# Expert MLP phase restaged: the down projection of one expert is interleaved with the up projections of the next, with weight-stream order, buffer counts and hooks reworked

A Trainium2 kernel in Tile, reviewed for correctness before it was run.

## The reference

~~~python
import math
import jax
import jax.numpy as jnp
from jax import lax
import numpy as np
D_MODEL = 1024
BATCH = 1
SEQ = 256
DEPTH = 2
N_MIXERS = 2
CONV_WIDTH = 3
N_HEADS = 8
HEAD_DIM = 64
V_DIM = 2 * HEAD_DIM
ROPE_THETA = 500000.0
ROT_DIM = HEAD_DIM // 4
Q_BLOCK = 128
D_FF = 2816
N_EXPERTS = 8
TOP_K = 2
D_FF_EXPERT = 3584
RMS_EPS = 1e-6
N_CONV_LAYERS = (DEPTH + 1) // 2
N_ATTN_LAYERS = DEPTH // 2
kernel_name = 'hybrid_shortconv_diffattn_moe_encoder'
def rmsnorm(x, g):
    xf = x.astype(jnp.float32)
    y = xf * lax.rsqrt(jnp.mean(xf * xf, axis=-1, keepdims=True) + RMS_EPS)
    return (y * g.astype(jnp.float32)).astype(x.dtype)
def swiglu(h, w1, w3, w2):
    return (jax.nn.silu(h @ w1) * (h @ w3)) @ w2
def short_conv_mixer(h, w_in, conv_w, w_out):
    S = h.shape[1]
    b_gate, c_gate, v = jnp.split(h @ w_in, 3, axis=-1)
    u = c_gate * v
    pad = CONV_WIDTH // 2
    up = jnp.pad(u, ((0, 0), (pad, pad), (0, 0)))
    conv = sum(up[:, j:j + S] * conv_w[j] for j in range(CONV_WIDTH))
    return (b_gate * conv) @ w_out
def rope_partial(t, cos, sin):
    half = ROT_DIM // 2
    t1 = t[..., :half]
    t2 = t[..., half:ROT_DIM]
    return jnp.concatenate([t1 * cos - t2 * sin, t2 * cos + t1 * sin, t[..., ROT_DIM:]], axis=-1)
def diff_attention(h, positions, w_in, q_norm, k_norm, lam_q1, lam_k1, lam_q2, lam_k2, subln, w_out, lambda_init):
    Bsz, S, _ = h.shape
    q, k, v = jnp.split(h @ w_in, 3, axis=-1)
    q = rmsnorm(q.reshape(Bsz, S, N_HEADS, 2, HEAD_DIM), q_norm)
    k = rmsnorm(k.reshape(Bsz, S, N_HEADS, 2, HEAD_DIM), k_norm)
    v = v.reshape(Bsz, S, N_HEADS, V_DIM)
    inv_freq = ROPE_THETA ** (-jnp.arange(0, ROT_DIM, 2, dtype=jnp.float32) / ROT_DIM)
    ang = positions.astype(jnp.float32)[..., None] * inv_freq
    cos = jnp.cos(ang)[:, :, None, None, :].astype(h.dtype)
    sin = jnp.sin(ang)[:, :, None, None, :].astype(h.dtype)
    q = rope_partial(q, cos, sin) * (HEAD_DIM ** -0.5)
    k = rope_partial(k, cos, sin)
    lam = (jnp.exp(jnp.sum(lam_q1.astype(jnp.float32) * lam_k1.astype(jnp.float32)))
           - jnp.exp(jnp.sum(lam_q2.astype(jnp.float32) * lam_k2.astype(jnp.float32)))
           + lambda_init)
    n_blk = S // Q_BLOCK
    qb = q.reshape(Bsz, n_blk, Q_BLOCK, N_HEADS, 2, HEAD_DIM).transpose(1, 0, 2, 3, 4, 5)
    def block(q_blk):
        s = jnp.einsum('bqhcd,bkhcd->bhcqk', q_blk, k).astype(jnp.float32)
        p = jax.nn.softmax(s, axis=-1)
        a = p[:, :, 0] - lam * p[:, :, 1]
        return jnp.einsum('bhqk,bkhe->bqhe', a.astype(v.dtype), v)
    o = lax.map(block, qb)
    o = o.transpose(1, 0, 2, 3, 4).reshape(Bsz, S, N_HEADS, V_DIM)
    o = rmsnorm(o, subln) * (1.0 - lambda_init)
    return o.reshape(Bsz, S, N_HEADS * V_DIM) @ w_out
def moe_swiglu(h, router, w1, w3, w2):
    Bsz, S, D = h.shape
    t = h.reshape(Bsz * S, D)
    logits = (t @ router).astype(jnp.float32)
    top_v, top_i = lax.top_k(logits, TOP_K)
    gates = jax.nn.softmax(top_v, axis=-1)
    combine = jnp.sum(jax.nn.one_hot(top_i, N_EXPERTS, dtype=jnp.float32) * gates[..., None], axis=1)
    out = jnp.zeros_like(t)
    for e in range(N_EXPERTS):
        out = out + combine[:, e:e + 1].astype(t.dtype) * swiglu(t, w1[e], w3[e], w2[e])
    return out.reshape(Bsz, S, D)
def setup_inputs(seed: int = 0) -> dict:
    key = jax.random.key(seed)
    ks = iter(jax.random.split(key, 32))
    D = D_MODEL
    QKV = 2 * N_HEADS * HEAD_DIM * 2 + N_HEADS * V_DIM
    def nrm(shape, scale):
        return jax.random.normal(next(ks), shape, jnp.float32) * scale
    def gain(shape):
        return 1.0 + 0.05 * jax.random.normal(next(ks), shape, jnp.float32)
    return {
        'x': jax.random.normal(next(ks), (BATCH, SEQ, D), jnp.float32),
        'positions': jnp.broadcast_to(jnp.arange(SEQ, dtype=jnp.int32), (BATCH, SEQ)),
        'norm_mix': gain((DEPTH, D)),
        'norm_ffn': gain((DEPTH, D)),
        'conv_in': nrm((N_CONV_LAYERS, D, 3 * D), D ** -0.5),
        'conv_w': nrm((N_CONV_LAYERS, CONV_WIDTH, D), CONV_WIDTH ** -0.5),
        'conv_out': nrm((N_CONV_LAYERS, D, D), D ** -0.5),
        'attn_in': nrm((N_ATTN_LAYERS, D, QKV), D ** -0.5),
        'q_norm': gain((N_ATTN_LAYERS, HEAD_DIM)),
        'k_norm': gain((N_ATTN_LAYERS, HEAD_DIM)),
        'lam_q1': nrm((N_ATTN_LAYERS, HEAD_DIM), 0.1),
        'lam_k1': nrm((N_ATTN_LAYERS, HEAD_DIM), 0.1),
        'lam_q2': nrm((N_ATTN_LAYERS, HEAD_DIM), 0.1),
        'lam_k2': nrm((N_ATTN_LAYERS, HEAD_DIM), 0.1),
        'subln': gain((N_ATTN_LAYERS, V_DIM)),
        'attn_out': nrm((N_ATTN_LAYERS, N_HEADS * V_DIM, D), (N_HEADS * V_DIM) ** -0.5),
        'ffn_w1': nrm((N_CONV_LAYERS, D, D_FF), D ** -0.5),
        'ffn_w3': nrm((N_CONV_LAYERS, D, D_FF), D ** -0.5),
        'ffn_w2': nrm((N_CONV_LAYERS, D_FF, D), D_FF ** -0.5),
        'router': nrm((N_ATTN_LAYERS, D, N_EXPERTS), D ** -0.5),
        'moe_w1': nrm((N_ATTN_LAYERS, N_EXPERTS, D, D_FF_EXPERT), D ** -0.5),
        'moe_w3': nrm((N_ATTN_LAYERS, N_EXPERTS, D, D_FF_EXPERT), D ** -0.5),
        'moe_w2': nrm((N_ATTN_LAYERS, N_EXPERTS, D_FF_EXPERT, D), D_FF_EXPERT ** -0.5),
    }
def reference(x, positions, norm_mix, norm_ffn, conv_in, conv_w, conv_out, attn_in, q_norm, k_norm,
              lam_q1, lam_k1, lam_q2, lam_k2, subln, attn_out, ffn_w1, ffn_w3, ffn_w2,
              router, moe_w1, moe_w3, moe_w2):
    for i in range(DEPTH):
        j = i // N_MIXERS
        h = rmsnorm(x, norm_mix[i])
        if i % N_MIXERS == 0:
            x = x + short_conv_mixer(h, conv_in[j], conv_w[j], conv_out[j])
        else:
            lambda_init = 0.8 - 0.6 * math.exp(-0.3 * i)
            x = x + diff_attention(h, positions, attn_in[j], q_norm[j], k_norm[j], lam_q1[j], lam_k1[j],
                                   lam_q2[j], lam_k2[j], subln[j], attn_out[j], lambda_init)
        h = rmsnorm(x, norm_ffn[i])
        f = i // 2
        if i % 2 == 0:
            x = x + swiglu(h, ffn_w1[f], ffn_w3[f], ffn_w2[f])
        else:
            x = x + moe_swiglu(h, router[f], moe_w1[f], moe_w3[f], moe_w2[f])
    return x
_drawn_inputs = setup_inputs
def setup_inputs(seed=0):
    import zlib
    import numpy as np
    out = dict(_drawn_inputs(seed))
    spreads = {}
    factors = {'lam_q1': 3.224, 'lam_k1': 8.0, 'lam_q2': 2.744, 'lam_k2': 5.128}
    for name, (base, spread) in spreads.items():
        noise = np.random.default_rng([zlib.crc32(name.encode()), seed]).standard_normal(out[name].shape)
        drawn = base * np.exp(spread * noise) if base else spread * noise
        out[name] = jnp.asarray(drawn.astype(out[name].dtype))
    for name, factor in factors.items():
        out[name] = (out[name] * factor).astype(out[name].dtype)
    return out
~~~

## The kernel before

This version passed the check below.

Parts that the change does not touch are left out, as marked.

~~~python
import math
from contextlib import ExitStack
import numpy as np
import concourse.bass as bass
import concourse.tile as tile
from concourse import mybir
from concourse.bass import ds
from concourse._compat import with_exitstack
F32 = mybir.dt.float32
F32R = mybir.dt.float32r
I32 = mybir.dt.int32
BF16 = mybir.dt.bfloat16
AF = mybir.ActivationFunctionType
OP = mybir.AluOpType
AX = mybir.AxisListType
ET = mybir.EngineType
PSUM = bass.MemoryType.PSUM
P = 128
D = 1024
KD = D // P
NT = 256
NB = NT // P
DFF = 2816
KF = DFF // P
NE = 8
DFE = 3584
KE = DFE // P
NH = 8
HD = 64
ROT = 16
THETA = 500000.0
EPS = 1e-6
LAMBDA_INIT = 0.8 - 0.6 * math.exp(-0.3 * 1)
UNIT = 2048
RAW = 8
SPL = 4
GB = 3
HB = 1
NARROW = 64
ORDER = (0, 7, 1, 6, 2, 5, 3, 4)
WIDE = 4
def _round12(v):
    m, e = math.frexp(v)
# ... lines 44 to 56 left out
def kernel_body(ctx: ExitStack, tc: tile.TileContext, x_in, positions, norm_mix, norm_ffn, conv_in,
                       conv_w, conv_out, attn_in, q_norm, k_norm, lam_q1, lam_k1, lam_q2, lam_k2, subln,
                       attn_out, ffn_w1, ffn_w3, ffn_w2, router, moe_w1, moe_w3, moe_w2, out):
    nc = tc.nc
    V, S, T = nc.vector, nc.scalar, nc.tensor
    const = ctx.enter_context(tc.tile_pool(name="const", bufs=1))
    small = ctx.enter_context(tc.tile_pool(name="small", bufs=2))
    rawp = ctx.enter_context(tc.tile_pool(name="raw", bufs=RAW))
    splp = ctx.enter_context(tc.tile_pool(name="spl", bufs=SPL))
    work = ctx.enter_context(tc.tile_pool(name="work", bufs=2))
    psum = ctx.enter_context(tc.tile_pool(name="psum", bufs=4, space=PSUM))
    def mm_bank(name="mm"):
        return psum.tile([P, 512], F32, name=name, tag="mm", bufs=4)
    def yd_bank(name="yd"):
        return psum.tile([P, 512], F32, name=name, tag="yd", bufs=2)
    def tp_bank(name="tp"):
        return psum.tile([P, 512], F32, name=name, tag="tp", bufs=2)
# ... lines 74 to 77 left out
    def split(hi, lo, src):
        S.activation(hi, src, AF.Copy)
        V.tensor_tensor(lo, src, hi.bitcast(F32), op=OP.subtract)
    class Stream:
        def __init__(self, units, whole=0):
            self.units = units
            self.whole = whole
            self.raw = {}
            self.spl = {}
# ... lines 87 to 89 left out
        def dma_to(self, j):
            while self.nd <= min(j, len(self.units) - 1):
                src, nk, nf = self.units[self.nd]
                src = src()
                r = rawp.tile([P, UNIT], F32, name="raw", tag="raw")
                rv = r[:, :nk * nf].rearrange("p (k f) -> p k f", k=nk)
                parts = 2 if self.nd == len(self.units) - 1 else 1
                for i in range(parts):
                    k = slice(i * nk // parts, (i + 1) * nk // parts)
                    nc.sync.dma_start(rv[:, k], src[:, k])
                self.raw[self.nd] = r
                self.nd += 1
        def split_to(self, j):
            while self.ns <= min(j, len(self.units) - 1):
                i = self.ns
                self.dma_to(i)
                _, nk, nf = self.units[i]
                n = nk * nf
                r = self.raw.pop(i)
                hi = splp.tile([P, UNIT], F32R, name="whi", tag="whi")
                lo = splp.tile([P, UNIT], F32R, name="wlo", tag="wlo")
                step = n if i >= self.whole else n // 2
                for c in range(0, n, step):
                    split(hi[:, c:c + step], lo[:, c:c + step], r[:, c:c + step])
                self.spl[i] = [t[:, :n].rearrange("p (k f) -> p k f", k=nk) for t in (hi, lo)]
                self.ns += 1
                self.dma_to(i + RAW)
        def get(self, i):
            self.split_to(i)
            return self.spl[i]
        def release(self, ahead=SPL):
            self.spl.pop(self.done)
            self.done += 1
            self.split_to(self.done - 1 + ahead)
    def cols(w, c0, cw, k0, nk):
        def src():
            a = w() if callable(w) else w
            return a[k0 * P:(k0 + nk) * P, c0:c0 + cw].rearrange("(k p) f -> p k f", p=P)
        return (src, nk, cw)
    def down_units(w, k0, k1):
        return [cols(w, 0, D, k, 2) for k in range(k0, k1, 2)]
    ci, co = conv_in[0], conv_out[0]
    f1, f3, f2 = ffn_w1[0], ffn_w3[0], ffn_w2[0]
    ai, ao = attn_in[0], attn_out[0]
    units = []
    for j in range(4):
        for part in (1, 2, 0):
            units.append(cols(ci, part * D + j * 256, 256, 0, KD))
    units += down_units(co, 0, KD)
    FCH = [(c0, min(512, DFF - c0)) for c0 in range(0, DFF, 512)]
    FPARTS = [(0, 3), (3, len(FCH))]
    for n0, n1 in FPARTS:
        for c0, cw in FCH[n0:n1]:
            nk = min(KD, UNIT // cw)
            for w in (f1, f3):
                for k0 in range(0, KD, nk):
                    units.append(cols(w, c0, cw, k0, nk))
        units += down_units(f2, 4 * n0, min(4 * n1, KF))
    for c0 in (0, 1024, 2048, 512, 1536, 2560):
        for k0 in (0, 4):
            units.append(cols(ai, c0, 512, k0, 4))
    units += down_units(ao, 0, KD)
    ECH = DFE // 512
    def expert_units(w1, w3, w2):
        us = []
        for n in range(ECH):
            for w in (w1, w3):
                for k0 in (0, 4):
                    us.append(cols(w, n * 512, 512, k0, 4))
            if n >= 1:
                us += down_units(w2, 4 * n - 4, 4 * n)
        return us + down_units(w2, KE - 4, KE)
    chosen = {}
    def expert_of(i):
        if i not in chosen:
            chosen[i] = nc.values_load(chosen["tile"][0:1, i:i + 1], engines=[ET.SP], min_val=0, max_val=NE - 1)
        return chosen[i]
    def weights_of(w, i):
        return lambda: w[0, ds(expert_of(i), 1)].rearrange("o k f -> (o k) f")
    n_static = len(units)
    units += expert_units(moe_w1[0, 0], moe_w3[0, 0], moe_w2[0, 0])
    for i in range(1, NE):
        units += expert_units(*(weights_of(w, i) for w in (moe_w1, moe_w3, moe_w2)))
    st = Stream(units, n_static)
    x = const.tile([P, NB, D], F32)
    xf = x_in.rearrange("o (b p) d -> (o b) p d", p=P)
    outf = out.rearrange("o (b p) d -> (o b) p d", p=P)
    gains = {}
    def load_gain(key, ap, row, eng=nc.gpsimd):
        g = work.tile([P, D], F32, name="gain", tag="gain", bufs=1)
# ... lines 180 to 182 left out
    hp = phases.enter_context(tc.tile_pool(name="hp", bufs=1))
    ph1 = ctx.enter_context(ExitStack())
    p1 = ph1.enter_context(tc.tile_pool(name="p1", bufs=1))
    p1s = ph1.enter_context(tc.tile_pool(name="p1s", bufs=1))
    jp = p1.tile([P, P], I32)
    nc.gpsimd.iota(jp, pattern=[[1, P]], base=0, channel_multiplier=-1)
    ident = const.tile([P, P], F32)
# ... lines 190 to 192 left out
    load_gain("conv", norm_mix, 0, nc.sync)
    st.dma_to(4)
    rows = p1.tile([24, P], F32)
    nc.sync.dma_start(rows, conv_w.rearrange("o l (k p) -> (o l k) p", p=P))
    posi = p1s.tile([P, NB], I32)
    nc.sync.dma_start(posi, positions.rearrange("o (b p) -> p (o b)", p=P))
    rows2 = p1.tile([3 + KD, P], F32)
# ... lines 200 to 202 left out
    nc.sync.dma_start(rows2[2:3, :], subln)
    nc.sync.dma_start(rows2[3:3 + KD, :], norm_ffn[1:2].rearrange("l (k p) -> (l k) p", p=P))
    grot = p1s.tile([P, 2, ROT], F32)
    lams = p1.tile([P, 4, HD], F32)
# ... lines 207 to 210 left out
    rsb = p1s.tile([P, KD, NE], F32)
    nc.sync.dma_start(rsb, router[0].rearrange("(k p) e -> p k e", p=P))
    st.dma_to(RAW - 1)
    warm = const.tile([P, 1], F32)
    V.memset(warm, 0.0)
    S.activation(warm, warm, AF.Silu)
    slot1 = const.tile([P, P], F32)
    nc.gpsimd.iota(slot1, pattern=[[1, P]], base=1, channel_multiplier=0, allow_small_or_imprecise_dtypes=True)
    jme = p1s.tile([P, NE, NE], F32)
    nc.gpsimd.iota(jme, pattern=[[-1, NE], [1, NE]], base=0, channel_multiplier=0,
                   allow_small_or_imprecise_dtypes=True)
    lower = const.tile([P, NE, NE], F32)
    tri = const.tile([P, P], BF16)
    ones = const.tile([P, P], BF16)
    def rsqrt(m, n, out=None):
        def t_(name, dt=F32):
            return small.tile([P, n], dt, name=name, tag=f"{name}{n}")
# ... lines 228 to 230 left out
        def times(out, a, c, y):
            if n == 1:
                V.scalar_tensor_tensor(out, a, c, y, op0=OP.mult if c is m else OP.add, op1=OP.mult)
            elif c is m:
                V.tensor_tensor(out, a, m, op=OP.mult)
                V.tensor_tensor(out, out, y, op=OP.mult)
            else:
                V.scalar_tensor_tensor(out, a, c, y, op0=OP.add, op1=OP.mult)
        r, p, q, y1 = t_("rt"), t_("rp"), t_("rq"), t_("rz")
# ... lines 240 to 242 left out
        times(y1, q, 1.875, y)
        r, p, y2 = t_("rt"), t_("rp"), t_("ry2") if out is None else out
        times(r, y1, m, y1)
        V.tensor_scalar(p, r, -0.5, 1.5, op0=OP.mult, op1=OP.add)
# ... lines 247 to 252 left out
    def norm_begin():
        return work.tile([P, D], F32, name="y", tag="y"), small.tile([P, 2], F32, name="ss", tag="ss")
    def rstd_of(ss, out=None):
        m = small.tile([P, 1], F32, name="ms", tag="ms")
# ... lines 257 to 272 left out
    def norm_T(b, hh, hl):
        for q in range(2):
            c = slice(4 * q, 4 * q + 4)
            split(hh[:, c, tok(b)], hl[:, c, tok(b)], transpose4(ys[b], 4 * q))
    def proj(outs, xt, w, tsl, first, last, c0=0, cw=None):
        hi, lo = w
        cw = cw or hi.shape[2] // len(outs)
        nk = hi.shape[1]
        for kk in range(nk):
            *xs, c = xt(kk)
            a = xs[0][:, c, tsl]
            passes = [(a, hi), (a, lo)] + [(x[:, c, tsl], hi) for x in xs[1:]]
            for j, (l, m) in enumerate(passes):
                for i, o in enumerate(outs):
                    T.matmul(o, lhsT=l, rhs=m[:, kk, c0 + i * cw:c0 + (i + 1) * cw], start=first and kk + j == 0,
                             stop=last and kk == nk - 1 and j == len(passes) - 1)
    def whole(xs, k0=0):
        return lambda k: (*xs, k0 + k)
    def chunked(tiles, k0):
        return lambda k: (*tiles[(k0 + k) // 4], (k0 + k) % 4)
    def order(n, lead_in, lead_out):
        lead_out = min(lead_out, n - lead_in)
# ... lines 295 to 300 left out
    def add_x(b, banks, halves=(0, 1)):
        for i in halves:
            bank = banks[i]
            added = V.tensor_tensor(x[:, b, i * 512:(i + 1) * 512], bank, x[:, b, i * 512:(i + 1) * 512], op=OP.add)
        return added
    class Down:
        def __init__(self, u0, nu, xt):
            self.u0, self.nu, self.xt = u0, nu, xt
            self.banks = {}
        def step(self, b, i):
            if i == 0:
                f = yd_bank if b == 0 else mm_bank
                self.banks[b] = [f("yd0"), f("yd1")]
            proj(self.banks[b], self.xt(2 * i), st.get(self.u0 + i), tok(b), i == 0, i == self.nu - 1)
            if i == self.nu - 1:
                add_x(b, self.banks[b])
            if b == NB - 1:
                st.release()
        def last(self, b, n, then=lambda half: None, hold=False):
            for half in range(2):
                for i in range(self.nu - n, self.nu):
                    proj([self.banks[b][half]], self.xt(2 * i), st.get(self.u0 + i), tok(b), i == 0,
                         i == self.nu - 1, half * 512, 512)
                    if half == 1 and b == NB - 1 and i < self.nu - 1 and not hold:
                        st.release()
                add_x(b, self.banks[b], (half,))
                then(half)
            if b == NB - 1 and not hold:
                st.release()
    def hpair():
        return (hp.tile([P, KD, NT], F32R, name="hh", tag="hh"), hp.tile([P, KD, NT], F32R, name="hl", tag="hl"))
# ... lines 332 to 337 left out
    with ph1:
# ... lines 339 to 341 left out
        for b in range(NB):
            norm_T(b, hh, hl)
        st.split_to(SPL - 1)
        load_gain("ffn", norm_ffn, 0)
        tpc = tp_bank()
        T.transpose(tpc[:, 0:24], rows, ident[:24, :24])
        cw_col = const.tile([P, 24], F32)
        V.tensor_copy(cw_col, tpc[:, 0:24])
        def gtile():
            return (p1.tile([P, 4, NT], F32R, name="gh", tag="gh", bufs=GB),
                    p1.tile([P, 4, NT], F32R, name="gl", tag="gl", bufs=GB))
        def cproj(u):
            parts = st.get(u)
            bank = mm_bank()
            for m in range(2):
                o = bank[:, m * NT:(m + 1) * NT]
                for k in range(KD):
                    hi, lo = parts
# ... lines 360 to 367 left out
        for j in range(4):
            pc = cproj(3 * j)
            csb = work.tile([P, 512], F32, name="csb", tag="w0")
# ... lines 371 to 373 left out
            u = work.tile([P, 2, NT], F32, name="u", tag="w1")
            V.tensor_tensor(u.rearrange("p m t -> p (m t)"), pv, csb, op=OP.mult)
            cv = work.tile([P, 2, NT], F32, name="cv", tag="w1")
# ... lines 377 to 383 left out
            z = work.tile([P, 2, NT], F32, name="z", tag="w0")
# ... lines 385 to 407 left out
        for part, (n0, n1) in enumerate(FPARTS):
# ... lines 409 to 413 left out
            def ffn_unit(b, i):
# ... lines 415 to 424 left out
                if which == 1:
                    s1b[b] = work.tile([P, 512], F32, name="s1", tag="w0")
                    S.activation(s1b[b][:, :cw], o, AF.Silu)
                    return
                g = work.tile([P, 512], F32, name="g", tag="w1")
# ... lines 430 to 457 left out
    with ExitStack() as ph:
        p2 = ph.enter_context(tc.tile_pool(name="p2", bufs=1))
        qT = p2.tile([P, NH, NT], F32, name="qT")
        kT = p2.tile([P, NH, NT], F32, name="kT", tag="kT")
# ... lines 462 to 464 left out
        def qk_unit(b, i):
# ... lines 466 to 474 left out
            if name == "v":
                if j == 0:
                    vt[b] = work.tile([P, D], F32, name="vt", tag="y")
                S.activation(vt[b][:, j * 512:(j + 1) * 512], bank, AF.Copy)
                return
            if (name, b) == ("q", 0):
                ssd[j] = small.tile([P, 32], F32, name="ss32", tag="ss32")
            t = p2.tile([P, 8, HD], F32, name="qkn", tag="t2k", bufs=6)
            S.activation(t.rearrange("p a d -> p (a d)"), bank, AF.Copy)
            sq = work.tile([P, 8, HD], F32, name="sq", tag="w0")
# ... lines 485 to 488 left out
        def qk_norm(j):
            m = small.tile([P, 32], F32, name="m32", tag="m32")
            V.tensor_scalar(m, ssd[j], EPS, None, op0=OP.add)
            rstd = rsqrt(m, 32)
            H = ROT // 2
            for b in range(NB):
                for nm, o, (c, s) in (("q", 16 * b, rope_q), ("k", 16 * b + 8, rope_k)):
                    t = qkn[b, nm, j]
                    V.tensor_tensor(t, t, rstd[:, o:o + 8].unsqueeze(2).to_broadcast([P, 8, HD]), op=OP.mult)
                    rr = work.tile([P, 2, 8, ROT], F32, name="rot", tag="w0")
# ... lines 499 to 513 left out
        def scores(i):
            b, h = steps[i]
            nmx = small.tile([P, 2], F32, name="nmx", tag="nmx")
            p = p2.tile([P, 2, NT], F32, name="p", tag="t2k", bufs=6)
            sm = small.tile([P, 2], F32, name="sm", tag="sm", bufs=4)
            sc = [mm_bank("sc")[:, :NT], yd_bank("sc")[:, :NT]]
            for c in range(2):
                r = slice(c * HD, (c + 1) * HD)
# ... lines 522 to 526 left out
        def weigh(i):
            p, sm = pr.pop(i)
            r = small.tile([P, 2], F32, name="r", tag="r", bufs=4)
            V.reciprocal(r, sm)
            w = small.tile([P, 1], F32, name="w", tag="w")
# ... lines 532 to 535 left out
        def weights_T(i):
            a, r = an.pop(i)
            tp = tp_bank()
            for kb in range(NB):
                T.transpose(tp[:, kb * P:(kb + 1) * P], a[:, kb * P:(kb + 1) * P], ident)
            aT = work.tile([P, NT], F32, name="aT", tag="w0")
            S.activation(aT, tp[:, :NT], AF.Copy)
            av[i] = (aT, r, tp)
        def attend(i):
            b, h = steps[i]
            aT, r, tp = av.pop(i)
            o = tp[:, NT:2 * NT]
            for kb in range(NB):
# ... lines 549 to 551 left out
            if h % 4 == 0:
                osb[b, c] = work.tile([P, 4, P], F32, name="osb", tag="w1")
                oss[b, c] = small.tile([P, 4], F32, name="os", tag="os")
            ob = osb[b, c]
            S.activation(ob[:, h % 4, :], o[:, :P], AF.Copy, scale=r[:, 0:1])
            S.activation(o[:, P:2 * P], ob[:, h % 4, :], AF.Square, accum_out=oss[b, c][:, h % 4:h % 4 + 1])
            if h % 4 == 3:
                m = small.tile([P, 4], F32, name="m4", tag="m4")
# ... lines 560 to 562 left out
        def o_T(b, q):
            tv = transpose4(osb.pop((b, q)).rearrange("p c e -> p (c e)"))
            o = oh[:, 4 * q:4 * q + 4, tok(b)]
            S.activation(o, tv, AF.Copy, scale=gsub)
            V.scalar_tensor_tensor(ol[:, 4 * q:4 * q + 4, tok(b)], tv, gsub, o.bitcast(F32), op0=OP.mult,
                                   op1=OP.subtract)
# ... lines 569 to 590 left out
        for j, (b, i) in enumerate(order(5, 0, 0)):
# ... lines 592 to 598 left out
            if j == 9:
                qk_T(1, 1)
        u0 += 12
        oh, ol = hpair()
        o_T(0, 0)
        down = Down(u0, 4, lambda k0: whole((oh, ol), k0))
        for i in range(6, 16):
            step(i)
# ... lines 607 to 616 left out
        rstdm = const.tile([P, NB], F32, name="rstdm")
        rstds = [rstdm[:, b:b + 1] for b in range(NB)]
        xt = p2.tile([P, NH, NT], F32, name="xt", tag="kT").rearrange("p h k -> p (h k)")
        logit = const.tile([P, NB, NE], F32, name="logit")
        sel1 = const.tile([P, NB, NE], F32, name="sel1")
        sel = const.tile([P, NB, NE], BF16, name="sel")
        lgs, nrm, late = {}, {}, {}
        def route_half(b, q):
# ... lines 625 to 627 left out
            lg = lgs[b]
            o = (b * KD + 4 * q) * P
            late["S"] = S.activation(xt[:, o:o + 512].rearrange("p (c t) -> p c t", c=4),
                                     transpose4(x[:, b, :], 4 * q), AF.Copy)
            squares(b, q, *nrm[b])
            for k in range(4 * q, 4 * q + 4):
                o = (b * KD + k) * P
                T.matmul(lg[:, :NE], lhsT=xt[:, o:o + P], rhs=rg[:, k, :], start=k == 0, stop=k == KD - 1)
            c = slice(q * 512, (q + 1) * 512)
            V.tensor_tensor(nrm[b][0][:, c], x[:, b, c], gains["moe"][:, c], op=OP.mult)
        def rank_block(b):
# ... lines 639 to 641 left out
            gt = small.tile([P, NE, NE], F32, name="gt", tag="gt", bufs=2)
            eq = small.tile([P, NE, NE], F32, name="eq", tag="eq", bufs=2)
            V.tensor_tensor(eq, lj, le, op=OP.is_equal)
            V.tensor_tensor(gt, lj, le, op=OP.is_gt)
            V.tensor_tensor(eq, eq, lower, op=OP.mult)
            V.tensor_tensor(gt, gt, eq, op=OP.add)
            rank = small.tile([P, NE], F32, name="rank", tag="rank", bufs=2)
            V.tensor_reduce(rank, gt, axis=AX.X, op=OP.add)
            V.tensor_scalar(sel[:, b, :], rank, 1.5, None, op0=OP.is_lt)
            V.tensor_scalar(sel1[:, b, :], rank, 0.5, None, op0=OP.is_lt)
        for q in range(2):
            route_half(0, q)
        def routing(half):
            route_half(1, half)
            if half == 0:
                rank_block(0)
                rstd_of(nrm[0][1], rstds[0])
        down.last(1, 3, routing, True)
        rstd_of(nrm[1][1], rstds[1])
        rank_block(1)
        u0 += 4
    phases.close()
    p3 = ctx.enter_context(tc.tile_pool(name="p3", bufs=1))
    p3s = ctx.enter_context(tc.tile_pool(name="p3s", bufs=1))
    slotn = p3.tile([P, P], F32)
    nc.gpsimd.iota(slotn, pattern=[[0, 2], [1, NARROW]], base=1, channel_multiplier=0,
                   allow_small_or_imprecise_dtypes=True)
    eids = p3s.tile([P, NE], F32)
# ... lines 670 to 673 left out
    def small2(name):
        return p3s.tile([P, NB], F32, name=name)
    def small8(name):
        return p3s.tile([P, NB, NE], F32, name=name)
# ... lines 678 to 684 left out
    def one_hot(e, slots, scale=None, table=None):
        table = posm if table is None else table
        pe = p3.tile([P, NB, P], F32, name="pe", tag="pe", bufs=2)
        for b in range(NB):
            if scale:
                late["V"] = V.tensor_scalar(pe[:, b, :], slots, table[:, b, e:e + 1], scale[b], op0=OP.is_equal,
                                            op1=OP.mult)
            else:
                V.tensor_scalar(pe[:, b, :], slots, table[:, b, e:e + 1], None, op0=OP.is_equal)
        return pe
    def gather(pe):
        xh = p3.tile([P, KD, P], F32R, name="xh", tag="xh", bufs=2)
        xl = p3.tile([P, KD, P], F32R, name="xl", tag="xl", bufs=2)
        for q in range(2):
            tp = tp_bank()
            for c in range(4):
                k = 4 * q + c
                for b in range(NB):
                    T.matmul(tp[:, c * P:(c + 1) * P], lhsT=hm[b][:, k * P:(k + 1) * P], rhs=pe[:, b, :],
                             start=b == 0, stop=b == NB - 1)
            split(xh[:, 4 * q:4 * q + 4, :], xl[:, 4 * q:4 * q + 4, :], tp.rearrange("p (c t) -> p c t", c=4))
        return xh, xl
    def gather_narrow(pe):
        xp = p3.tile([P, KD, P], F32R, name="xp", tag="xh", bufs=2)
        tp = tp_bank()
        for k in range(KD):
            for b in range(NB):
                T.matmul(tp[:, k * NARROW:(k + 1) * NARROW], lhsT=hm[b][:, k * P:(k + 1) * P], rhs=pe[:, b, :NARROW],
                         start=b == 0, stop=b == NB - 1)
        split(xp[:, :, :NARROW], xp[:, :, NARROW:], tp.rearrange("p (k t) -> p k t", k=KD))
        return (xp,)
    comb = small8("comb")
# ... lines 717 to 737 left out
    over = p3s.tile([P, 1], I32, name="over")
    order_i = p3s.tile([P, NE], I32, name="order_i")
    chosen["tile"] = order_i
    posr, combr = small8("posr"), small8("combr")
    caps = p3s.tile([P, NE], F32, name="caps")
    def grid(name):
        return p3s.tile([P, NE, NE], F32, name=name)
    def rank_experts():
# ... lines 746 to 748 left out
        cnt = p3s.tile([P, NE], F32, name="cnt")
        V.tensor_copy(cnt, cn[:, :NE])
        key = p3s.tile([P, NE], F32, name="key")
# ... lines 752 to 760 left out
        rank = p3s.tile([P, NE], F32, name="rankc")
# ... lines 762 to 764 left out
        at = p3s.tile([P, NE], F32, name="at")
        for i, r in enumerate(ORDER):
            V.memset(at[:, i:i + 1], float(r))
        move = grid("move")
        V.tensor_tensor(move, at.unsqueeze(2).to_broadcast([P, NE, NE]), rank[:, None, :].to_broadcast([P, NE, NE]),
                        op=OP.is_equal)
        V.tensor_tensor(eq, move, eids[:, None, :].to_broadcast([P, NE, NE]), op=OP.mult)
        order_f = p3s.tile([P, NE], F32, name="order_f")
        V.tensor_reduce(order_f, eq, axis=AX.X, op=OP.add)
        V.tensor_copy(order_i, order_f)
        for t, r in ((posm, posr), (comb, combr)):
            for b in range(NB):
                V.tensor_tensor(eq, move, t[:, b, None, :].to_broadcast([P, NE, NE]), op=OP.mult)
                V.tensor_reduce(r[:, b, :], eq, axis=AX.X, op=OP.add)
        V.tensor_tensor(cnt, cnt, caps, op=OP.subtract)
        top = p3s.tile([P, 1], F32, name="top")
# ... lines 781 to 783 left out
    def route_back(pe, e, table):
        tp = tp_bank()
        for b in range(NB):
            T.transpose(tp[:, b * P:(b + 1) * P], pe[:, b, :], ident)
        for b in range(NB):
            T.matmul(tp[:, NB * P:NB * P + 1], lhsT=pe[:, b, :], rhs=table[:, b, e:e + 1], start=b == 0,
                     stop=b == NB - 1)
        pT = p3.tile([P, NT], F32R, name="pT", tag="pT", bufs=2)
        S.activation(pT, tp[:, :NT], AF.Copy)
        gate = p3s.tile([P, 1], F32, name="gate", tag="gate", bufs=2)
        V.tensor_copy(gate, tp[:, NT:NT + 1])
        return pT, gate
    def activate(h1, h3):
        g = work.tile([P, 512], F32, name="g", tag="w1")
        V.tensor_tensor(g, h3, h1, op=OP.mult)
        parts = (p3.tile([P, 4, P], F32R, name="gh3", tag="gh", bufs=3),
                 p3.tile([P, 4, P], F32R, name="gl3", tag="gl", bufs=3))
        split(*parts, transpose4(g))
        return parts
    def activate_narrow(h1, h3):
        tp = tp_bank()
        for i, h in enumerate((h1, h3)):
            for c in range(4):
                o = (4 * i + c) * NARROW
                T.matmul(tp[:, o:o + NARROW], lhsT=h[:, c * P:(c + 1) * P], rhs=fold, start=True, stop=True)
        half = 4 * NARROW
        s1 = work.tile([P, half], F32, name="s1n", tag="w1")
        S.activation(s1, tp[:, :half], AF.Silu)
        g = work.tile([P, half], F32, name="gn", tag="w1")
        V.tensor_tensor(g, tp[:, half:], s1, op=OP.mult)
        gp = p3.tile([P, 4, P], F32R, name="gp", tag="gh", bufs=3)
        split(gp[:, :, :NARROW], gp[:, :, NARROW:], g.rearrange("p (c t) -> p c t", c=4))
        return (gp,)
    def expert(s, u0, xs, hooks=(), then=None):
        narrow = len(xs) == 1
        hooks = dict(hooks)
        full = slice(0, P)
        gt = {}
        u = u0
        yb = []
        def after():
            s.release()
            if u - u0 in hooks:
                hooks[u - u0]()
        def down(n):
            nonlocal u
            if n == 0:
                yb.extend([yd_bank("y0"), yd_bank("y1")])
            for i in range(2):
                end = (n, i) == (ECH - 1, 1)
                if end and then:
                    for half in range(2):
                        proj([yb[half]], chunked(gt, 4 * n + 2 * i), s.get(u), full, False, True, half * 512, 512)
                        then(half, yb[half])
                else:
                    proj(yb, chunked(gt, 4 * n + 2 * i), s.get(u), full, n + i == 0, end)
                u += 1
                after()
        for n in range(ECH):
            h1, h3 = mm_bank("h1"), mm_bank("h3")
            for which, bank in ((1, h1), (3, h3)):
                for half in range(2):
                    proj([bank], whole(xs, 4 * half), s.get(u), full, half == 0, half == 1)
                    u += 1
                    if which == 1 and half == 1:
                        s1 = work.tile([P, 512], F32, name="s1", tag="w0")
                        S.activation(s1, h1, AF.Copy if narrow else AF.Silu)
                    if which == 3 and half == 1:
                        if narrow:
                            s3 = work.tile([P, 512], F32, name="s3", tag="w0")
                            S.activation(s3, h3, AF.Copy)
                            gt[n] = activate_narrow(s1, s3)
                        else:
                            gt[n] = activate(s1, h3)
                    after()
            if n >= 1:
                down(n - 1)
        down(ECH - 1)
        return u, yb
    class Back:
        def __init__(self, pT, gate):
            self.pT, self.gate = pT, gate
            self.yh = p3.tile([P, D], F32R, name="yh", tag="yh")
            self.yl = p3.tile([P, D], F32R, name="yl", tag="yl")
        def scale(self, i, bank):
            c = slice(i * 512, (i + 1) * 512)
            S.activation(self.yh[:, c], bank, AF.Copy, scale=self.gate)
            V.scalar_tensor_tensor(self.yl[:, c], bank, self.gate, self.yh[:, c].bitcast(F32), op0=OP.mult,
                                   op1=OP.subtract)
        def scatter(self, b, i, bank_of=yd_bank, store=False):
            c = slice(i * 512, (i + 1) * 512)
            bank = bank_of("sct")
            T.matmul(bank, lhsT=self.pT[:, tok(b)], rhs=self.yh[:, c], start=True, stop=False)
            T.matmul(bank, lhsT=self.pT[:, tok(b)], rhs=self.yl[:, c], start=False, stop=True)
            V.tensor_tensor(x[:, b, c], bank, x[:, b, c], op=OP.add)
            if store:
                nc.sync.dma_start(outf[b][:, c], x[:, b, c])
    pe = one_hot(0, slot1, rstds)
    with tc.issue_after(late["S"].ins), tc.issue_after(late["V"].ins):
        st.release()
    xs = gather(pe)
    with tc.issue_after(late["S"].ins), tc.issue_after(late["V"].ins):
        st.release()
        st.release()
    for b in range(NB):
        S.activation(hm[b], hm[b], AF.Copy, scale=rstds[b])
    pe = one_hot(0, slot1)
    fold = p3.tile([P, P], F32, name="fold")[:, :NARROW]
    V.tensor_tensor(fold, ident[:, :NARROW], ident[:, NARROW:], op=OP.add)
    last = None
    def is_wide(e):
        return ORDER[e] < WIDE
    for e in range(NE):
        box = {}
        def back(b, last=last):
            if last is not None:
                for i in range(2):
                    last.scatter(b, i)
        def early(e=e):
            if e == 0:
                gates()
                rank_experts()
        def hot(e=e, pe=pe):
            box["back"] = route_back(pe, e, combr)
            if e + 1 < NE:
                box["pe"] = one_hot(e + 1, slot1 if is_wide(e + 1) else slotn, table=posr)
        def ahead(e=e):
            if e + 1 < NE:
                box["x"] = (gather if is_wide(e + 1) else gather_narrow)(box["pe"])
        def final(half, bank, box=box):
            if half == 0:
                box["y"] = Back(*box["back"])
            box["y"].scale(half, bank)
            for b in range(NB):
                box["y"].scatter(b, half, mm_bank, store=True)
        u0, yb = expert(st, u0, xs, {1: early, 2: lambda: back(0), 4: lambda: back(1), 30: hot, 33: ahead},
                        final if e == NE - 1 else None)
        if e + 1 < NE:
            last = Back(*box["back"])
            for i in range(2):
                last.scale(i, yb[i])
            pe, xs = box["pe"], box["x"]
    flag = nc.values_load(over[0:1, 0:1], min_val=0, max_val=1)
    with tc.If(flag > 0):
        V.tensor_tensor(posm, posm, caps[:, None, :].to_broadcast([P, NB, NE]), op=OP.subtract)
        with tc.For_i(0, 2, 1):
            with tc.For_i(0, NE, 1) as ei:
                w1e = moe_w1[0, ds(ei, 1)].rearrange("o k f -> (o k) f")
                w3e = moe_w3[0, ds(ei, 1)].rearrange("o k f -> (o k) f")
                w2e = moe_w2[0, ds(ei, 1)].rearrange("o k f -> (o k) f")
                s2 = Stream(expert_units(w1e, w3e, w2e))
                pe2 = one_hot(0, slot1)
                xs2 = gather(pe2)
                pT2, gate2 = route_back(pe2, 0, comb)
                _, yb2 = expert(s2, 0, xs2)
                y2 = Back(pT2, gate2)
                for i in range(2):
                    y2.scale(i, yb2[i])
                for b in range(NB):
                    for i in range(2):
                        y2.scatter(b, i)
                for t in (posm, comb):
                    sh = p3s.tile([P, NB, NE], F32, name="sh", tag="sh")
# ... lines 947 to 952 left out
def prepare_attention(g, got):
# ... lines 954 to 956 left out
    H = ROT // 2
    freq = p1.tile([P, H], F32, name="freq")
# ... lines 959 to 961 left out
    posf = p1.tile([P, NB], F32, name="posf")
    V.tensor_copy(posf, posi)
    yield
    def t16(name):
        return p1.tile([P, NB, H], F32, name=name)
# ... lines 967 to 970 left out
    a1r = p1.tile([P, NB, H], F32R, name="a1r")
# ... lines 972 to 979 left out
    it = p1.tile([P, NB, H], I32, name="it")
    ft, r = t16("ft"), t16("r")
    def whole(t):
        V.tensor_copy(it, t)
        yield
# ... lines 985 to 988 left out
    for c in _turn_parts(6):
        for a in (a1, a2):
            V.tensor_scalar(r, a, c, None, op0=OP.mult)
            yield
            yield from whole(r)
            V.tensor_tensor(turns, turns, r, op=OP.add)
            yield
    yield from whole(turns)
    def wrap(t):
        V.tensor_scalar(ft, t, 0.5, None, op0=OP.is_gt)
# ... lines 999 to 1016 left out
    for i in range(2):
        c = const.tile([P, NB, ROT], F32, name=f"cos{i}")
        s = const.tile([P, NB, ROT], F32, name=f"sin{i}")
# ... lines 1020 to 1032 left out
    R = rows2.shape[0]
    T.transpose(tp[:, 0:R], rows2, g["ident"][:R, :R])
    gcol2 = const.tile([P, R], F32, name="gcol2")
    V.tensor_copy(gcol2, tp[:, 0:R])
    yield
    rg = const.tile([P, KD, NE], F32, name="rg")
    V.tensor_tensor(rg, rsb, gcol2[:, 3:R].unsqueeze(2).to_broadcast([P, KD, NE]), op=OP.mult)
    yield
    V.tensor_scalar(lower, jme, 0.0, None, op0=OP.is_lt)
# ... lines 1042 to 1046 left out
    gsub = const.tile([P, 1], F32, name="gsub")
    V.tensor_scalar(gsub, gcol2[:, 2:3], 1.0 - LAMBDA_INIT, None, op0=OP.mult)
    yield
    lj = p1.tile([P, HD], F32, name="lj")
    ls = p1.tile([P, 2], F32, name="ls")
# ... lines 1052 to 1055 left out
    le = p1.tile([P, 2], F32, name="le")
    S.activation(le, ls, AF.Exp)
    neglam = const.tile([P, 1], F32, name="neglam")
# ... lines 1059 to 1063 left out
_INS = ['x', 'positions', 'norm_mix', 'norm_ffn', 'conv_in', 'conv_w', 'conv_out', 'attn_in', 'q_norm', 'k_norm',
        'lam_q1', 'lam_k1', 'lam_q2', 'lam_k2', 'subln', 'attn_out', 'ffn_w1', 'ffn_w3', 'ffn_w2', 'router',
        'moe_w1', 'moe_w3', 'moe_w2']
_OUTS = [((1, 256, 1024), 'float32')]
def kernel(**inputs):
# ... lines 1069 to 1074 left out
    for name in _INS:
        a = np.ascontiguousarray(inputs[name])
        arrays[f"in_{name}_dram"] = a
        args.append(nc.dram_tensor(f"in_{name}_dram", a.shape, _mybir.dt.from_np(a.dtype), kind="ExternalInput").ap())
    for i, (shape, dtype) in enumerate(_OUTS):
        dt = _mybir.dt.from_np(np.dtype(dtype))
        args.append(nc.dram_tensor(f"out_{i}_dram", shape, dt, kind="ExternalOutput").ap())
# ... lines 1082 to 1086 left out
~~~

## The change

The MoE phase becomes a pipeline over nine stages. Stage e runs the two up projections of expert e while the down projection of expert e-1 fills the gaps, so the tensor engine no longer waits for an expert's last activation before its final down chunks. The weight stream is reordered to match. All seven activated chunks of an expert are kept in one shared tag of `GT` slots, paid for by fewer raw buffers, a single `xl` buffer, and `yh` placed in the idle gain slot.

~~~diff
--- before.py
+++ after.py
@@ -31,10 +31,11 @@
 THETA = 500000.0
 EPS = 1e-6
 LAMBDA_INIT = 0.8 - 0.6 * math.exp(-0.3 * 1)
 UNIT = 2048
-RAW = 8
+RAW = 6
 SPL = 4
+GT = 17
 GB = 3
 HB = 1
 NARROW = 64
 ORDER = (0, 7, 1, 6, 2, 5, 3, 4)
@@ -149,28 +150,35 @@
         for k0 in (0, 4):
             units.append(cols(ai, c0, 512, k0, 4))
     units += down_units(ao, 0, KD)
     ECH = DFE // 512
-    def expert_units(w1, w3, w2):
+    def stage_units(up, w2):
         us = []
         for n in range(ECH):
-            for w in (w1, w3):
+            for w in up:
                 for k0 in (0, 4):
                     us.append(cols(w, n * 512, 512, k0, 4))
-            if n >= 1:
+            if n >= 1 and w2 is not None:
                 us += down_units(w2, 4 * n - 4, 4 * n)
-        return us + down_units(w2, KE - 4, KE)
+        return us + (down_units(w2, KE - 4, KE) if w2 is not None else [])
     chosen = {}
     def expert_of(i):
         if i not in chosen:
             chosen[i] = nc.values_load(chosen["tile"][0:1, i:i + 1], engines=[ET.SP], min_val=0, max_val=NE - 1)
         return chosen[i]
     def weights_of(w, i):
         return lambda: w[0, ds(expert_of(i), 1)].rearrange("o k f -> (o k) f")
+    def expert_weights(i):
+        if i == 0:
+            return [w[0, 0] for w in (moe_w1, moe_w3, moe_w2)]
+        return [weights_of(w, i) for w in (moe_w1, moe_w3, moe_w2)]
     n_static = len(units)
-    units += expert_units(moe_w1[0, 0], moe_w3[0, 0], moe_w2[0, 0])
-    for i in range(1, NE):
-        units += expert_units(*(weights_of(w, i) for w in (moe_w1, moe_w3, moe_w2)))
+    w2 = None
+    for i in range(NE):
+        *up, w2_next = expert_weights(i)
+        units += stage_units(up, w2)
+        w2 = w2_next
+    units += stage_units((), w2)
     st = Stream(units, n_static)
     x = const.tile([P, NB, D], F32)
     xf = x_in.rearrange("o (b p) d -> (o b) p d", p=P)
     outf = out.rearrange("o (b p) d -> (o b) p d", p=P)
@@ -693,9 +701,9 @@
                 V.tensor_scalar(pe[:, b, :], slots, table[:, b, e:e + 1], None, op0=OP.is_equal)
         return pe
     def gather(pe):
         xh = p3.tile([P, KD, P], F32R, name="xh", tag="xh", bufs=2)
-        xl = p3.tile([P, KD, P], F32R, name="xl", tag="xl", bufs=2)
+        xl = p3.tile([P, KD, P], F32R, name="xl", tag="xl")
         for q in range(2):
             tp = tp_bank()
             for c in range(4):
                 k = 4 * q + c
@@ -795,10 +803,10 @@
         return pT, gate
     def activate(h1, h3):
         g = work.tile([P, 512], F32, name="g", tag="w1")
         V.tensor_tensor(g, h3, h1, op=OP.mult)
-        parts = (p3.tile([P, 4, P], F32R, name="gh3", tag="gh", bufs=3),
-                 p3.tile([P, 4, P], F32R, name="gl3", tag="gl", bufs=3))
+        parts = (p3.tile([P, 4, P], F32R, name="gh3", tag="g3", bufs=GT),
+                 p3.tile([P, 4, P], F32R, name="gl3", tag="g3", bufs=GT))
         split(*parts, transpose4(g))
         return parts
     def activate_narrow(h1, h3):
         tp = tp_bank()
@@ -810,24 +818,22 @@
         s1 = work.tile([P, half], F32, name="s1n", tag="w1")
         S.activation(s1, tp[:, :half], AF.Silu)
         g = work.tile([P, half], F32, name="gn", tag="w1")
         V.tensor_tensor(g, tp[:, half:], s1, op=OP.mult)
-        gp = p3.tile([P, 4, P], F32R, name="gp", tag="gh", bufs=3)
+        gp = p3.tile([P, 4, P], F32R, name="gp", tag="g3", bufs=GT)
         split(gp[:, :, :NARROW], gp[:, :, NARROW:], g.rearrange("p (c t) -> p c t", c=4))
         return (gp,)
-    def expert(s, u0, xs, hooks=(), then=None):
-        narrow = len(xs) == 1
+    def stage(s, u0, xs, gt, hooks=(), then=None):
+        narrow = xs is not None and len(xs) == 1
         hooks = dict(hooks)
         full = slice(0, P)
-        gt = {}
+        made = {}
         u = u0
         yb = []
-        def after():
-            s.release()
-            if u - u0 in hooks:
-                hooks[u - u0]()
         def down(n):
             nonlocal u
+            if gt is None:
+                return
             if n == 0:
                 yb.extend([yd_bank("y0"), yd_bank("y1")])
             for i in range(2):
                 end = (n, i) == (ECH - 1, 1)
@@ -837,34 +843,38 @@
                         then(half, yb[half])
                 else:
                     proj(yb, chunked(gt, 4 * n + 2 * i), s.get(u), full, n + i == 0, end)
                 u += 1
-                after()
+                s.release()
         for n in range(ECH):
-            h1, h3 = mm_bank("h1"), mm_bank("h3")
-            for which, bank in ((1, h1), (3, h3)):
-                for half in range(2):
-                    proj([bank], whole(xs, 4 * half), s.get(u), full, half == 0, half == 1)
-                    u += 1
-                    if which == 1 and half == 1:
-                        s1 = work.tile([P, 512], F32, name="s1", tag="w0")
-                        S.activation(s1, h1, AF.Copy if narrow else AF.Silu)
-                    if which == 3 and half == 1:
-                        if narrow:
-                            s3 = work.tile([P, 512], F32, name="s3", tag="w0")
-                            S.activation(s3, h3, AF.Copy)
-                            gt[n] = activate_narrow(s1, s3)
-                        else:
-                            gt[n] = activate(s1, h3)
-                    after()
+            if xs is not None:
+                h1, h3 = mm_bank("h1"), mm_bank("h3")
+                for which, bank in ((1, h1), (3, h3)):
+                    for half in range(2):
+                        proj([bank], whole(xs, 4 * half), s.get(u), full, half == 0, half == 1)
+                        u += 1
+                        if which == 1 and half == 1:
+                            s1 = work.tile([P, 512], F32, name="s1", tag="w0")
+                            S.activation(s1, h1, AF.Copy if narrow else AF.Silu)
+                        if which == 3 and half == 1:
+                            if narrow:
+                                s3 = work.tile([P, 512], F32, name="s3", tag="w0")
+                                S.activation(s3, h3, AF.Copy)
+                                made[n] = activate_narrow(s1, s3)
+                            else:
+                                made[n] = activate(s1, h3)
+                        s.release()
+                        at = (n, 2 * (which // 3) + half)
+                        if at in hooks:
+                            hooks[at]()
             if n >= 1:
                 down(n - 1)
         down(ECH - 1)
-        return u, yb
+        return u, made, yb
     class Back:
         def __init__(self, pT, gate):
             self.pT, self.gate = pT, gate
-            self.yh = p3.tile([P, D], F32R, name="yh", tag="yh")
+            self.yh = work.tile([P, D], F32R, name="yh", tag="gain", bufs=1)
             self.yl = p3.tile([P, D], F32R, name="yl", tag="yl")
         def scale(self, i, bank):
             c = slice(i * 512, (i + 1) * 512)
             S.activation(self.yh[:, c], bank, AF.Copy, scale=self.gate)
@@ -892,9 +902,11 @@
     V.tensor_tensor(fold, ident[:, :NARROW], ident[:, NARROW:], op=OP.add)
     last = None
     def is_wide(e):
         return ORDER[e] < WIDE
-    for e in range(NE):
+    backs = {}
+    gt, last = None, None
+    for e in range(NE + 1):
         box = {}
         def back(b, last=last):
             if last is not None:
                 for i in range(2):
@@ -903,40 +915,44 @@
             if e == 0:
                 gates()
                 rank_experts()
         def hot(e=e, pe=pe):
-            box["back"] = route_back(pe, e, combr)
+            backs[e] = route_back(pe, e, combr)
             if e + 1 < NE:
                 box["pe"] = one_hot(e + 1, slot1 if is_wide(e + 1) else slotn, table=posr)
         def ahead(e=e):
             if e + 1 < NE:
                 box["x"] = (gather if is_wide(e + 1) else gather_narrow)(box["pe"])
         def final(half, bank, box=box):
             if half == 0:
-                box["y"] = Back(*box["back"])
+                box["y"] = Back(*backs.pop(NE - 1))
             box["y"].scale(half, bank)
             for b in range(NB):
                 box["y"].scatter(b, half, mm_bank, store=True)
-        u0, yb = expert(st, u0, xs, {1: early, 2: lambda: back(0), 4: lambda: back(1), 30: hot, 33: ahead},
-                        final if e == NE - 1 else None)
-        if e + 1 < NE:
-            last = Back(*box["back"])
+        if e == NE:
+            back(0)
+            back(1)
+        u0, gt, yb = stage(st, u0, xs, gt, {(0, 0): early, (0, 1): lambda: back(0), (0, 3): lambda: back(1),
+                                            (5, 1): hot, (6, 0): ahead}, final if e == NE else None)
+        if 0 < e < NE:
+            last = Back(*backs.pop(e - 1))
             for i in range(2):
                 last.scale(i, yb[i])
-            pe, xs = box["pe"], box["x"]
+        pe, xs = box.get("pe"), box.get("x")
     flag = nc.values_load(over[0:1, 0:1], min_val=0, max_val=1)
     with tc.If(flag > 0):
         V.tensor_tensor(posm, posm, caps[:, None, :].to_broadcast([P, NB, NE]), op=OP.subtract)
         with tc.For_i(0, 2, 1):
             with tc.For_i(0, NE, 1) as ei:
                 w1e = moe_w1[0, ds(ei, 1)].rearrange("o k f -> (o k) f")
                 w3e = moe_w3[0, ds(ei, 1)].rearrange("o k f -> (o k) f")
                 w2e = moe_w2[0, ds(ei, 1)].rearrange("o k f -> (o k) f")
-                s2 = Stream(expert_units(w1e, w3e, w2e))
+                s2 = Stream(stage_units((w1e, w3e), None) + stage_units((), w2e))
                 pe2 = one_hot(0, slot1)
                 xs2 = gather(pe2)
                 pT2, gate2 = route_back(pe2, 0, comb)
-                _, yb2 = expert(s2, 0, xs2)
+                u2, gt2, _ = stage(s2, 0, xs2, None)
+                _, _, yb2 = stage(s2, u2, None, gt2)
                 y2 = Back(pT2, gate2)
                 for i in range(2):
                     y2.scale(i, yb2[i])
                 for b in range(NB):
~~~

## The check

The check is the build for the chip, then a run in the instruction-level simulator with its race detector on. The run must end, and the outputs must be finite and agree with the reference within bounds. The ways it can end:

A. it passes
B. a data race: two accesses to the same memory (SBUF, PSUM or DRAM) that nothing orders, a PSUM bank conflict among them
C. a semaphore race: a wait that different increments can meet, or an increment or clear that is not ordered with a wait and can change what the wait sees
D. deadlock or hang: instructions wait on each other for ever, whether the build finds the cycle, the simulator stops, or the run times out
E. NaN or inf turns up in an output or on the way
F. wrong values: finite, but they differ from the reference by more than the check allows
G. a read of memory that was never written or still holds another tile's data, or an access out of bounds
H. the build refuses the kernel: no space, an operand or instruction that the hardware rules do not allow, or a check of the builder such as low-precision accumulation
I. the chip stops the program with an error

## The review, before the run

**Weight order against consumption.** `stage_units` emits 28 up units for expert 0. It then emits 4 up units per chunk, with 2 down units of the previous expert after each chunk from n=1 and 2 at the end (42 in all). The final 14 are down units only. `stage` consumes in that order: `down(n - 1)` for n>=1, then `down(ECH - 1)`, and `down` returns without advancing `u` when `gt is None`. The fallback stream is 28 + 14, and its second call starts at `u2` = 28. Safe.

**`g3` slots, the riskiest count.** By `ORDER`, experts 0, 2, 4, 6 are wide (14 tiles each) and 1, 3, 5, 7 narrow (7 each).
- Narrow after wide: 14 live, 15 after n=0, 16 after n=1, then `down(0)` frees two. The peak is 16.
- Wide after narrow: 7 live, 9 after n=0, 11 at n=1, then one freed per chunk. The count reaches 16 at n=6.
- Fallback: 14.

All fit in `GT = 17`. Strict rotation also works: the fourth tile of expert 1 takes expert 0's first slot at n=3, after `down(0)` at n=1.

**SBUF space.** `g3` takes 17 × 2 KiB = 34 KiB where `gh`/`gl` took 12 KiB, so +22 KiB. `RAW` 8→6 returns 16 KiB, `xl` 4 KiB and `yh` 4 KiB. The net is 2 KiB less in the last phase, and earlier phases only gain room.

**`yh` in tag `gain`, bufs=1.** The last visible reader of the gain is `gains["moe"]` in `route_half`, before this phase. Each `Back` is scattered before the next is built. The tile is itself F32R and written by `S.activation`, so its matmul operand dtype holds.

**`xl` single buffer.** `gather` for a wide expert runs during a narrow stage, when the previous `xl` is already dead. `xh` still has two slots for current and next.

**`pT` and `gate`, two slots.** `route_back(e)` runs in stage e at (5,1). Its `pT` is last read in stage e+2 at (0,3), and the third allocation comes at (5,1) of stage e+2. `gate` is last read at the end of stage e+1. At most two of each are live.

**PSUM.** The `yd` pair is scaled at the end of a stage and reused by the scatters at (0,1) and (0,3). `down(0)` claims it only at n=1. In stage 8 `back(0)` and `back(1)` run before the stage. `final` scatters through `mm` banks, and no up projection needs those any more.

**Every expert scattered once.** `last` is set for e=1..7, covering experts 0..6, and scattered in stages 2..8. Expert 7 goes through `final`, which stores after its add. `hot` and `ahead` are not called when `xs` is None, and `box.get` yields None there.

**Hooks.** The first four land on the same units as before (old 1, 2, 4, 30). `ahead` moves to (6,0), still after `hot` filled `box["pe"]`.

**Dynamic expert index.** The DMA look-ahead is about ten units, so the load for expert 1 is traced around n=4 of stage 0. `order_i` was written by `early` at (0,0). One new fact is that two loaded indices are alive at once on SP, since the w2 units of expert i follow the load of expert i+1. Each `values_load` result is kept separately in `chosen[i]`, so this should hold.

**Stream depth.** The prefetch is `dma_to(RAW - 1)`, then `dma_to(i + RAW)` after each split, giving six raw tiles. `release` keeps four split units. Every tag is feasible in code order, so no slot cycle appears.

**Numerics.** Products, accumulation order and expert order are unchanged. Narrow down projections take their form from the `gt` tuple, not from the current stage's `narrow` flag.

The least trusted places are the two overlapping SP index values and the exact SBUF total, part of which lies in lines not shown.

A 86%, B 2%, C 1%, D 4%, E 1%, F 3%, G 1%, H 2%, I 0%.

Forecast: A.

## The result

The version passed the check.

## An earlier try

An earlier version of this change deadlocked:

~~~text
DeadlockException: Deadlock detected!
Tile wlo_219 (needed by I-221, InstTensorTensor from kernel.py::81) is waiting for a slot of tag 'raw0' of pool 'raw' (bufs=1); all of that tag's slots are held by raw_91.
Tile gain_1243 (needed by I-1244, InstDMACopy from kernel.py::188) is waiting for a slot of tag 'gain' (without tag= or offset=, a tile's tag is its name) of pool 'work' (bufs=1); all of that tag's slots are held by gain_248.
Tile wlo_225 (needed by I-227, InstTensorTensor from kernel.py::81) is waiting for a slot of tag 'raw1' of pool 'raw' (bufs=1); all of that tag's slots are held by raw_93.
Tile wlo_231 (needed by I-233, InstTensorTensor from kernel.py::81) is waiting for a slot of tag 'raw2' of pool 'raw' (bufs=1); all of that tag's slots are held by raw_95.
Tile wlo_237 (needed by I-239, InstTensorTensor from kernel.py::81) is waiting for a slot of tag 'raw3' of pool 'raw' (bufs=1); all of that tag's slots are held by raw_97.
Tile mm_526 (needed by I-527, InstMatmult from kernel.py::369) is waiting for a slot of tag 'mm' (without tag= or offset=, a tile's tag is its name) of pool 'psum' (bufs=4); all of that tag's slots are held by mm_254, mm_324, mm_394, mm_465.
[cut]
~~~

From that version to this one:

~~~diff
--- before.py
+++ after.py
@@ -26,20 +26,20 @@
 DFE = 3584
 KE = DFE // P
 NH = 8
 HD = 64
 ROT = 16
 THETA = 500000.0
 EPS = 1e-6
 LAMBDA_INIT = 0.8 - 0.6 * math.exp(-0.3 * 1)
 UNIT = 2048
-RAW = 9
-SPL = 5
+RAW = 6
+SPL = 4
 GT = 17
 GB = 3
 HB = 1
 NARROW = 64
 ORDER = (0, 7, 1, 6, 2, 5, 3, 4)
 WIDE = 4
 def _round12(v):
     m, e = math.frexp(v)
     return math.ldexp(round(m * 4096.0), e - 12)
@@ -86,47 +86,47 @@
             self.raw = {}
             self.spl = {}
             self.nd = 0
             self.ns = 0
             self.done = 0
         def dma_to(self, j):
             while self.nd <= min(j, len(self.units) - 1):
                 src, nk, nf = self.units[self.nd]
                 src = src()
-                r = rawp.tile([P, UNIT], F32, name="raw", tag=f"raw{self.nd % RAW}", bufs=1)
+                r = rawp.tile([P, UNIT], F32, name="raw", tag="raw")
                 rv = r[:, :nk * nf].rearrange("p (k f) -> p k f", k=nk)
                 parts = 2 if self.nd == len(self.units) - 1 else 1
                 for i in range(parts):
                     k = slice(i * nk // parts, (i + 1) * nk // parts)
                     nc.sync.dma_start(rv[:, k], src[:, k])
                 self.raw[self.nd] = r
                 self.nd += 1
         def split_to(self, j):
             while self.ns <= min(j, len(self.units) - 1):
                 i = self.ns
                 self.dma_to(i)
                 _, nk, nf = self.units[i]
                 n = nk * nf
                 r = self.raw.pop(i)
                 hi = splp.tile([P, UNIT], F32R, name="whi", tag="whi")
-                lo = rawp.tile([P, UNIT], F32R, name="wlo", tag=f"raw{i % RAW}", bufs=1)
+                lo = splp.tile([P, UNIT], F32R, name="wlo", tag="wlo")
                 step = n if i >= self.whole else n // 2
                 for c in range(0, n, step):
                     split(hi[:, c:c + step], lo[:, c:c + step], r[:, c:c + step])
                 self.spl[i] = [t[:, :n].rearrange("p (k f) -> p k f", k=nk) for t in (hi, lo)]
                 self.ns += 1
+                self.dma_to(i + RAW)
         def get(self, i):
             self.split_to(i)
             return self.spl[i]
         def release(self, ahead=SPL):
             self.spl.pop(self.done)
             self.done += 1
-            self.dma_to(self.done - 1 + RAW)
             self.split_to(self.done - 1 + ahead)
     def cols(w, c0, cw, k0, nk):
         def src():
             a = w() if callable(w) else w
             return a[k0 * P:(k0 + nk) * P, c0:c0 + cw].rearrange("(k p) f -> p k f", p=P)
         return (src, nk, cw)
     def down_units(w, k0, k1):
         return [cols(w, 0, D, k, 2) for k in range(k0, k1, 2)]
     ci, co = conv_in[0], conv_out[0]
~~~

## Why

**What the two runs decide.** The earlier try already had `GT = 17`. The diff between the two versions touches only the weight stream: `RAW`, `SPL`, the tags and slot counts of `raw` and `wlo`, the pool of `wlo`, and where `dma_to` is called. That version deadlocked and this one passed.

**The earlier cycle.** With `RAW = 9`, tag `raw0` belongs to units 0, 9, 18 and so on, with one slot.
- The first tile in code order is unit 0's raw, written by the DMA in `dma_to`.
- The second is unit 0's `lo`, allocated in `split_to` as `tag=f"raw{i % RAW}"`.
- Unit 9's raw comes only later, through `release`.

So `raw_91` is the earlier tile and `wlo_219` the later one. The instruction that first writes `lo`, `V.tensor_tensor(lo, src, hi.bitcast(F32), op=OP.subtract)`, also reads `src`, which is that raw tile. The raw slot is freed only after its last reader, and that reader cannot start without the slot. The tool shows the same for `raw1` to `raw3`. The `gain` and `mm` lines, whose holders also come first, read as consequences. The text does not prove that, and it is cut.

**Why the stream holds now.** `lo` has its own tag in `splp`. Unit i+6's raw reuses unit i's slot through `self.dma_to(i + RAW)`, traced after the splits that read unit i. After the first four units, a split uses the slots of a unit whose matmuls were traced before `release`. The SBUF cost is equal: 9 + 5 tiles of 8 KiB before, 6 + 4 + 4 now, 112 KiB either way.

**`g3`.** A wide expert leaves 14 tiles. The next narrow one reaches 16 at n=1, before `down(0)` frees two. A wide expert after a narrow one also reaches 16, at n=6. `GT = 17` covers both. Below 16, a tile would wait for a down step that stands later in the code. Whether the scheduler would get through by reordering is not run.

**Gates and scatters.** The down projection of expert e-1 ends in stage e, after `hot` has already built expert e's gate. The dictionary `backs`, read by `Back(*backs.pop(e - 1))`, keeps the two apart. Taking the result from the current trip's `box` would scale by the wrong expert's gate (not run). At most two `pT` tiles are live: expert e's is last read no later than (0, 3) of stage e+2, and the third is built at (5, 1) of that stage.

**The last stage.** With `xs` None no hook fires, so the explicit `back(0)` and `back(1)` under `if e == NE:` scatter expert 6. Without them its contribution would be lost (not run).

**`yh` and `xl`.** `yh` in the one-slot tag `gain` rests on two facts: the last gain read shown, `gains["moe"]` in `route_half`, stands before this phase, and each `Back` is scattered before the next is built, expert 7's inside `final`. `xl` with one slot relies on `ORDER` alternating wide and narrow experts. A wide expert's gather at (6, 0) then falls in a narrow stage that reads no `xl`.

**Expert indices.** Unit 28, expert 1's first load, is traced when unit 22 is split, on the nineteenth release of stage 0, at n=4. `order_i` was written at (0, 0). A look-ahead of 28 units or more would load the index too early (not run).

**Not settled.** The stream edits were made together, so no run separates the tag from the depths; the code and the tool text single out the tag. Nothing shown says whether the inputs set `over`, so the fallback with its two `stage` calls may be built without being executed.

## On a chip

A pass gives no speed: six raw loads of 1 MiB must still feed the tensor engine, and the Trainium skill's page on TensorE says an idle window of about 3.4 µs halves its clock. Whether the chip gives the same values, and whether the fallback does, rests on nothing shown.

## The review in hindsight

The forecast was right. Its main support was counting live `g3` tiles over both wide/narrow transitions to a peak of 16 against 17. Following `pT`, `gate`, `yh` and the `yd` banks to their last readers across stages closed the other new lifetimes. It also caught the explicit `back` calls that stand in for hooks in stage 8.

The thin step is the stream: "Every tag is feasible in code order, so no slot cycle appears." The review named the depths, six and four, and `dma_to(i + RAW)` after each split, which is why unit i+6's raw can take unit i's slot. What it left unsaid is that `lo` does not share a tag with the raw tile its first writer reads; the change leaves that as it was in the version before. The earlier try failed exactly there. The conclusion was still correct.

## What to carry to other kernels

When a buffer is moved into another tag to save space, check whether the instruction that first writes the new tile also reads the tile that holds the slot. With one slot per tag that is a deadlock on the first trip, as the earlier try showed. When a loop is restaged so that results live one stage longer, recount every tag at its peak on each kind of transition, and check that per-trip state is not consumed under the next trip's name.
